# A change to a kernel

A Trainium2 kernel in raw Bass. Each change is traced through the code before it is run; then its result is given, and at the end why.

## The inputs

From the reference program:

~~~python
D_MODEL = 1024
BATCH = 1
SEQ = 1024
DEPTH = 1
MIX_W = D_MODEL
M_HEADS = 4
M_HEAD_DIM = MIX_W // (2 * M_HEADS)
M_W = M_HEADS * M_HEAD_DIM
M_CHUNK = 128
CONV_K = 5
N_GATE = 4 * M_HEADS
A_HEADS = 4
A_V_DIM = (MIX_W - M_W) // A_HEADS
A_NOPE = A_V_DIM
A_ROPE = A_NOPE // 2
A_W = A_HEADS * A_V_DIM
Q_LORA = 3 * D_MODEL // 8
KV_LORA = D_MODEL // 4
ROPE_BASE = 10000.0
Q_BLOCK = 128
N_GROUPS = 4
EXP_PER_GROUP = 8
N_EXPERTS = N_GROUPS * EXP_PER_GROUP
TOP_K = 2
D_EXPERT = D_MODEL // 2
MOE_BLOCK = 128
POS_OFFSET_MAX = 1024
LN_EPS = 1e-5
RMS_EPS = 1e-6
IN_SIZES = (M_W, M_W, M_W, M_W, N_GATE, Q_LORA, KV_LORA, A_ROPE)
N_IN = 4 * M_W + N_GATE + Q_LORA + KV_LORA + A_ROPE
kernel_name = 'hymba_mlstm_mla_hmoe_deepnorm_encoder'
_drawn_inputs = setup_inputs
def setup_inputs(seed: int = 0) -> dict:
    key = jax.random.key(seed)
    ks = iter(jax.random.split(key, 48))
    f32 = jnp.float32
    L, D = DEPTH, D_MODEL
    beta = (8.0 * DEPTH) ** -0.25
    def nrm(shape, scale):
        return scale * jax.random.normal(next(ks), shape, f32)
    x = nrm((BATCH, SEQ, D), 1.0)
    c = nrm((BATCH, D), 1.0)
    positions = (jnp.arange(SEQ, dtype=jnp.int32)[None, :]
                 + jax.random.randint(next(ks), (BATCH, 1), 0, POS_OFFSET_MAX, dtype=jnp.int32))
    fb = jnp.linspace(3.0, 6.0, M_HEADS, dtype=f32)
    zb = jnp.zeros((M_HEADS,), f32)
    gate_base = jnp.stack([zb, fb, zb, fb])
    return {
        'x': x,
        'c': c,
        'positions': positions,
        'w_ada': nrm((L, D, 6 * D), 0.5 * D ** -0.5),
        'b_ada': nrm((L, 6 * D), 0.02),
        'w_in': nrm((L, D, N_IN), D ** -0.5),
        'conv_w': nrm((L, CONV_K, 2 * M_W), CONV_K ** -0.5),
        'conv_b': nrm((L, 2 * M_W), 0.02),
        'gate_b': gate_base[None] + nrm((L, 4, M_HEADS), 0.1),
        'mh_norm_g': 1.0 + nrm((L, M_W), 0.02),
        'q_norm_g': 1.0 + nrm((L, Q_LORA), 0.02),
        'kv_norm_g': 1.0 + nrm((L, KV_LORA), 0.02),
        'w_uq': nrm((L, Q_LORA, A_HEADS * (A_NOPE + A_ROPE)), Q_LORA ** -0.5),
        'w_ukv': nrm((L, KV_LORA, A_HEADS * (A_NOPE + A_V_DIM)), KV_LORA ** -0.5),
        'attn_norm_g': 1.0 + nrm((L, A_W), 0.02),
        'w_out': nrm((L, MIX_W, D), beta * MIX_W ** -0.5),
        'ln1_g': 1.0 + nrm((L, D), 0.02),
        'ln1_b': nrm((L, D), 0.02),
        'w_rg': nrm((L, D, N_GROUPS), D ** -0.5),
        'b_rg': nrm((L, N_GROUPS), 0.01),
        'w_re': nrm((L, D, N_EXPERTS), D ** -0.5),
        'b_re': nrm((L, N_EXPERTS), 0.01),
        'w_gate': nrm((L, N_EXPERTS, D, D_EXPERT), D ** -0.5),
        'w_up': nrm((L, N_EXPERTS, D, D_EXPERT), D ** -0.5),
        'w_down': nrm((L, N_EXPERTS, D_EXPERT, D), beta * D_EXPERT ** -0.5),
        'ln2_g': 1.0 + nrm((L, D), 0.02),
        'ln2_b': nrm((L, D), 0.02),
    }
def setup_inputs(seed=0):
    import zlib
    import numpy as np
    out = dict(_drawn_inputs(seed))
    spreads = {}
    factors = {'conv_b': 8.0,
     'mh_norm_g': 22.0,
     'q_norm_g': 8.0,
     'kv_norm_g': 4.097,
     'attn_norm_g': 14.253,
     'b_rg': 8.0,
     'b_re': 5.828,
     'ln2_g': 7.73,
     'ln2_b': 7.83}
    for name, (base, spread) in spreads.items():
        noise = np.random.default_rng([zlib.crc32(name.encode()), seed]).standard_normal(out[name].shape)
        drawn = base * np.exp(spread * noise) if base else spread * noise
        out[name] = jnp.asarray(drawn.astype(out[name].dtype))
    for name, factor in factors.items():
        out[name] = (out[name] * factor).astype(out[name].dtype)
    return out
~~~

## The kernel

This version passes the check below. Parts that the changes do not touch are left out, as marked.

~~~python
from contextlib import ExitStack, contextmanager
import numpy as np
import concourse.bass as bass
from concourse import mybir
F32 = mybir.dt.float32
I32 = mybir.dt.int32
ALU = mybir.AluOpType
ACT = mybir.ActivationFunctionType
AX = mybir.AxisListType.X
P = 128
D = 1024
T = 1024
TT = T // P
KD = D // P
H = 4
HD = 128
# ... lines 17 to 24 left out
QSCALE = HD ** -0.5
# ... lines 26 to 69 left out
        self.eng, self.sem, self.n, self.off = eng, sem, 0, 0
# ... lines 71 to 90 left out
class Kernel:
# ... lines 92 to 98 left out
    def sem(self, name):
        self.live.append(self.nc.alloc_semaphore(name=name))
        return self.live[-1]
    def clear_semaphores(self, kept=()):
        self.nc.clear_and_free_semaphores([s for s in self.live if not any(s is k for k in kept)])
        self.nc.all_engine_barrier()
        self.live = list(kept)
# ... lines 106 to 112 left out
    def build(self):
        nc = self.nc
        with self.ctx:
            self.ps = self.ctx.enter_context(nc.psum_tensor("ps", [P, 8, 512], F32))
# ... lines 117 to 120 left out
            with ExitStack() as mix:
# ... lines 122 to 143 left out
                self.clear_semaphores(kept=[*self.s_gg, self.s_wkv])
# ... lines 145 to 158 left out
    def project_tokens(self):
        nc, ps, cst, mod = self.nc, self.ps, self.cst, self.mod
# ... lines 161 to 182 left out
        with ExitStack() as x, nc.Block() as block:
# ... lines 184 to 291 left out
            def _(act):
# ... lines 293 to 298 left out
                def partial(i):
# ... lines 300 to 303 left out
                    nc.scalar.copy(part[:, i % 2, 0:n], ps[:, 7, 0:n]).then_inc(s_part, 1)
# ... lines 305 to 307 left out
                def turned(t):
                    act.wait_ge(s_tr, t + 1)
                    nc.scalar.copy(self.uT[:, 0:4, t * P:(t + 1) * P], ps[:, 2 * t, :].rearrange("p (k t) -> p k t", k=4)).then_inc(s_ua, 1)
# ... lines 311 to 319 left out
                def latents(t):
                    act.wait_ge(s_g[3], t + 1)
                    nc.scalar.copy(self.ckv[:, t, :], ps[:, 5, 0:256])
                    nc.scalar.copy(self.kr[:, t, :], ps[:, 5, 256:320]).then_inc(s_e[3], 1)
                def first_latents(t):
                    at = first_at[t][3][1]
                    nc.scalar.copy(self.ckv[:, t, CKV2:KVL], ps[:, 5, at:at + KVL - CKV2])
                    nc.scalar.copy(self.kr[:, t, :], ps[:, 5, at + KVL - CKV2:at + 208]).then_inc(s_e[3], 1)
# ... lines 328 to 432 left out
    def project_channels(self, up):
        nc, ps = self.nc, self.ps
# ... lines 435 to 466 left out
        with ExitStack() as x, nc.Block() as block:
# ... lines 468 to 497 left out
            def _(sp):
# ... lines 499 to 528 left out
                with nc.allow_non_contiguous_dma("one sum to a chunk"):
# ... lines 530 to 595 left out
            def _(act):
# ... lines 597 to 608 left out
                for c in range(7):
# ... lines 610 to 613 left out
                    a.copy(raw[:, j, 2:T + 2], ps[:, 2 * j:2 * j + 2, :].rearrange("p a b -> p (a b)")).then_inc(s_raw[j], 1)
# ... lines 615 to 620 left out
                a.copy(raw[:, 1, 2:T // 2 + 2], ps[:, 2, :]).then_inc(s_lraw, 1)
# ... lines 622 to 627 left out
                a.copy(raw[:, 1, T // 2 + 2:T + 2], ps[:, 3, :]).then_inc(s_lraw, 1)
# ... lines 629 to 675 left out
                def convolved(c):
                    j = c % 2
                    dve.wait_ge(s_raw[j], c // 2 + 1)
                    if c > 1:
                        dve.wait_ge(s_act[j], c // 2)
                    ch.link(v.tensor_scalar(acc[:, j], raw[:, j, 0:T], cw[:, c, 0:1], cw[:, c, 5:6], ALU.mult, ALU.add))
                    for tap in range(1, 5):
                        op = v.scalar_tensor_tensor(out=acc[:, j], in0=raw[:, j, tap:tap + T], scalar=cw[:, c, tap:tap + 1],
                                                    in1=acc[:, j], op0=ALU.mult, op1=ALU.add)
                        if tap < 4:
                            ch.link(op)
                    op.then_inc(s_cv[j], 1)
                    dve.wait_ge(s_cv[j], c // 2 + 1)
                def convolved_last():
                    dve.wait_ge(s_act[1], 3)
                    for n, (t0, t1) in enumerate(SPLIT):
                        dve.wait_ge(s_lraw, n + 1)
                        part = acc[:, 1, t0:t1]
                        ch.link(v.tensor_scalar(part, raw[:, 1, t0:t1], cw[:, 7, 0:1], cw[:, 7, 5:6], ALU.mult, ALU.add))
                        for tap in range(1, 5):
                            op = v.scalar_tensor_tensor(out=part, in0=raw[:, 1, t0 + tap:t1 + tap], scalar=cw[:, 7, tap:tap + 1], in1=part,
                                                        op0=ALU.mult, op1=ALU.add)
                            if tap < 4:
                                ch.link(op)
                        op.then_inc(s_lcv, 1)
                        dve.wait_ge(s_lcv, n + 1)
                def columns():
                    dve.wait_ge(s_b, 1)
                    ch.link(v.tensor_copy(flat(bcol[:]), ps[:, 4, 0:64]))
                    ch.link(v.tensor_tensor(flat(self.acol[:]), flat(g2[:, 0]), flat(bcol[:]), ALU.subtract))
                    v.tensor_copy(ahc[:], self.acol[:].rearrange("p d c h -> p d h c")).then_inc(s_a, 1)
                def turned():
                    dve.wait_ge(s_at, 1)
                    v.tensor_copy(aT[:, 0:P], ps[0:64, 5, 0:P]).then_inc(s_atc, 1)
                    v.tensor_copy(aT[:, P:P + 1], ps[0:64, 5, P:P + 1]).then_inc(s_atc, 1)
                def maxima():
                    dve.wait_ge(s_rows, 48)
                    st = step[:].rearrange("h d c t -> h d (c t)")
                    v.tensor_tensor_scan(rows[:, 0, :], st[:, 0, :], rows[:, 0, :], 0.0, ALU.add, ALU.max).then_inc(s_M, 1)
                    v.tensor_tensor_scan(rows[:, 1, :][:, ::-1], st[:, 1, :][:, ::-1], rows[:, 1, :][:, ::-1], 0.0, ALU.add, ALU.max).then_inc(s_M, 1)
                def m_columns():
                    dve.wait_ge(s_mc, 1)
                    ch.link(v.tensor_copy(mcol[:, 1], ps[:, 6, 0:64].rearrange("p (d h c) -> p d c h", d=2, h=H)))
                    v.tensor_tensor(flat(mcol[:, 0]), flat(mcol[:, 1]), flat(bcol[:]), ALU.add).then_inc(s_mb, 1)
                def factors():
                    dve.wait_ge(s_mb2, 1)
                    ch.link(v.tensor_copy(mend[:].rearrange("p d q c h -> p (d q c h)"), ps[:, 7, 0:128]))
                    ch.link(v.memset(self.mext[:], 0.0))
                    ch.link(v.tensor_copy(self.mext[:, 0, 2:TT + 1, :], mend[:, 0, 0, 0:TT - 1, :]))
                    ch.link(v.tensor_copy(self.mext[:, 1, 1:TT, :], mend[:, 1, 0, 1:TT, :]))
                    for d in range(2):
                        ch.link(v.tensor_tensor(self.wg[:, d], self.acol[:, d], mend[:, d, 1], ALU.subtract))
                        op = v.tensor_tensor(self.dec[:, d], self.mext[:, d, 1:TT + 1, :], mend[:, d, 1], ALU.subtract)
                        if d == 0:
                            ch.link(op)
                    op.then_inc(s_f, 1)
                dve.wait_ge(s_cw, 96)
                convolved(0)
                columns()
                convolved(1)
                turned()
                convolved(2)
                convolved(3)
                maxima()
                convolved(4)
                convolved(5)
                m_columns()
                convolved(6)
                factors()
                convolved_last()
    def late_part(self, pool, ch, n, w):
        g = self.nc.gpsimd
        pool.wait_ge(self.s_lw[LATE_HOME[n]], 16 * LATE_HOME[:n + 1].count(LATE_HOME[n]))
        ch.link(g.tensor_tensor(w, w, self.ca[:].unsqueeze(2).to_broadcast([P, KD, PC]), ALU.mult))
        ch.link(g.tensor_tensor(w[:, 0:4, :], w[:, 0:4, :], w[:, 4:8, :], ALU.add))
        ch.link(g.tensor_tensor(w[:, 0:2, :], w[:, 0:2, :], w[:, 2:4, :], ALU.add))
        g.tensor_tensor(self.late_parts[:, n % AHEAD, :], w[:, 0, :], w[:, 1, :], ALU.add).then_inc(self.s_lpart, 1)
    def mlstm(self, up):
        nc, ps = self.nc, self.ps
        N = ("mm", "w", "a", "sc", "kt", "p", "kw", "q", "o", "cm", "h", "cn")
# ... lines 756 to 761 stand in the diff
        s_lpart = self.s_lpart
        w_ada = self.i["w_ada"].rearrange("(p k) n -> p k n", k=KD)
        self.hdir = self.uT[:].rearrange("p (d a) (c n) -> p d (a c) n", d=2, c=2)
        self.s_gg, self.s_wkv = [self.sem(f"lat_g_loaded{j}") for j in range(2)], self.sem("w_ukv_loaded")
        self.wkv = self.mod[:, 0:2, :]
        with ExitStack() as x, nc.Block() as block:
            sb = lambda n, s: self.sb(n, s, ctx=x)
            mb1, w, ab, p, q, kw = (sb(n, [P, 2, H, P]) for n in ("m_spread_odd", "W", "ab", "pT", "qs", "kw"))
            mb = [self.mb0, mb1]
            cst8 = sb("Caug", [P, 2, H, HD + 1])
            den = sb("den", [P, 2, H])
            hn = HD + 1
            w_late = [self.w_late0, sb("w_ada_late", [P, KD, PC])[:]]
            late_rows = [self.mod[:, 2, :], self.mod[:, 3, :], self.mod[:, 4, :], self.gate2[:]]
            late = lambda n: late_rows[n // 4][:, n % 4 * PC:(n % 4 + 1) * PC]
            HALVES = [(i, d) for i in range(TT) for d in range(2)]
            chunk = lambda i, d: i if d == 0 else TT - 1 - i
            cols = lambda i, d: slice(chunk(i, d) * P, (chunk(i, d) + 1) * P)
            @block.sync
            def _(sp):
                def modulation(n):
                    if n > AHEAD + 1:
                        sp.wait_ge(s_lpart, n - 1)
                    at = EARLY * 512 + n * PC
                    sp.dma_start(w_late[LATE_HOME[n]], w_ada[:, :, at:at + PC]).then_inc(s_lw[LATE_HOME[n]], 16)
                def maxima(i, d):
                    if i > 1:
                        sp.wait_ge(S["mm"][d], i - 1)
                        sp.wait_ge(S["a"][d], i - 1)
                    sp.dma_start(mb[i % 2][:, d], self.md[d][:, cols(i, d)].partition_broadcast(P)).then_inc(s_mb[d][i % 2], 16)
                def bias(r):
                    at = EARLY * 512 + r * D
                    sp.dma_start(late_rows[r], self.i["b_ada"][at:at + D].partition_broadcast(P)).then_inc(s_lb[r], 16)
                maxima(*HALVES[2])
                maxima(*HALVES[3])
                bias(0)
                modulation(AHEAD + 1)
                maxima(*HALVES[4])
                maxima(*HALVES[5])
                for k in range(len(HALVES) - 2):
                    if k + 6 < len(HALVES):
                        maxima(*HALVES[k + 6])
                    if k % 2 == 0 and 2 <= k <= 12:
                        modulation(AHEAD + 1 + k // 2)
                    if k % 4 == 1 and k // 4 < 3:
                        bias(k // 4 + 1)
                with nc.allow_non_contiguous_dma("gains with a channel to a partition"):
                    sp.dma_start(self.lat_g[:, 0:QL // P], self.i["q_norm_g"].rearrange("(k p) -> p k", p=P)).then_inc(self.s_gg[0], 16)
                    sp.dma_start(self.lat_g[:, QL // P:], self.i["kv_norm_g"].rearrange("(k p) -> p k", p=P)).then_inc(self.s_gg[1], 16)
                sp.wait_ge(s_lpart, len(HALVES) - 1)
                sp.dma_start(self.wkv, self.i["w_ukv"].rearrange("(k p) n -> p k n", p=P)).then_inc(self.s_wkv, 16)
            @block.gpsimd
            def _(pool):
                ch = Chain(pool, s_lsum)
                for n in range(AHEAD, len(HALVES)):
                    pool.wait_ge(s_ls, n - AHEAD + 1)
                    self.late_part(pool, ch, n, w_late[LATE_HOME[n]])
            @block.scalar
            def _(act):
                a = nc.scalar
                def decays(i, d):
                    c = chunk(i, d)
                    act.wait_ge(s_mb[d][i % 2], 16 * (i // 2 + 1))
                    if i > 0:
                        act.wait_ge(S["q"][d], i)
                    for h in range(H):
                        op = a.activation(ab[:, d, h, :], mb[i % 2][:, d, h, :], ACT.Exp, bias=self.mext[:, d, c + 1, h:h + 1], scale=-1.0)
                    op.then_inc(S["a"][d], 1)
                    act.wait_ge(S["mm"][d], i + 1)
                    for h in range(H):
                        op = a.activation(w[:, d, h, :], w[:, d, h, :], ACT.Exp, bias=self.acol[:, d, c, h:h + 1], scale=-1.0)
                    op.then_inc(S["w"][d], 1)
                def keys(i, d):
                    if i == TT - 1:
                        return
                    act.wait_ge(S["kt"][d], i + 1)
                    if i > 0:
                        act.wait_ge(S["cm"][d], i)
# ... lines 840 to 861 stand in the diff
                def key_turns(i, d):
                    if i == TT - 1:
                        return
                    if d == 1:
                        pe.wait_ge(S["kw"][0], i + 1)
                    elif i > 0:
                        pe.wait_ge(S["kw"][1], i)
                    for h in range(H):
                        m = t.transpose(ps[:, 2, h * P:(h + 1) * P], self.qkT[:, 4 + h, cols(i, d)], self.c(C_ID))
                    m.then_inc(S["kt"][d], 1)
                def outer(i, d):
                    c = chunk(i, d)
                    pe.wait_ge(S["p"][d], i + 1)
                    pe.wait_ge(S["q"][d], i + 1)
                    if i > 0:
                        pe.wait_ge(S["cn"][d], i)
                    if d == 1:
                        pe.wait_ge(S["h"][0], i + 1)
                    elif i > 0:
                        pe.wait_ge(S["h"][1], i)
                    for h in range(H):
                        o = ps[:, 3 + h // 2, (h % 2) * hn:(h % 2 + 1) * hn]
                        t.matmul(o, p[:, d, h, :], self.vaug[:, c, h, :], start=True, stop=False)
                        m = t.matmul(o, q[:, d, h, :], cst8[:, d, h, :], start=False, stop=True)
                    m.then_inc(S["o"][d], 1)
                def memory(i, d):
                    c = chunk(i, d)
                    if i == TT - 1:
                        return
                    pe.wait_ge(S["kw"][d], i + 1)
                    if d == 1:
                        pe.wait_ge(S["cn"][0], i + 1)
                    elif i > 0:
                        pe.wait_ge(S["cn"][1], i)
                    for h in range(H):
                        m = t.matmul(ps[:, 5 + h // 2, (h % 2) * hn:(h % 2 + 1) * hn], kw[:, d, h, :], self.vaug[:, c, h, :], start=True, stop=True)
                    m.then_inc(S["cm"][d], 1)
                def spread(n):
                    pe.wait_ge(s_lpart, n + 1)
                    if n > 0:
                        pe.wait_ge(s_late, n)
                    t.matmul(ps[:, 7, PC:2 * PC], self.c(C_ONE), self.late_parts[:, n % AHEAD, :], start=True, stop=True).then_inc(s_ls, 1)
                scores(0, 0)
                key_turns(0, 0)
                scores(0, 1)
                key_turns(0, 1)
                pe.wait_ge(s_c0, 1)
                for k, (i, d) in enumerate(HALVES):
                    outer(i, d)
                    memory(i, d)
                    if k + 2 < len(HALVES):
                        scores(*HALVES[k + 2])
                        key_turns(*HALVES[k + 2])
                    spread(k)
                self.keep_clocked(2, 3)
            @block.vector
            def _(dve):
                v = nc.vector
                ch = Chain(dve, s_v)
                po = ps[:, 3:5, 0:2 * hn].rearrange("p b (h e) -> p b h e", h=2)
                def masked(i, d):
                    dve.wait_ge(s_mb[d][i % 2], 16 * (i // 2 + 1))
                    if i > 0:
# ... lines 925 to 935 stand in the diff
                                           op0=ALU.mult, op1=ALU.mult).then_inc(S["q"][d], 1)
                def rows(i, d):
                    c = chunk(i, d)
                    dve.wait_ge(S["o"][d], i + 1)
                    den4 = den[:, d].rearrange("p (b h a) -> p b h a", b=2, a=1)
                    em4 = self.emm[:, d, c:c + 1, :].rearrange("p a (b h) -> p b h a", b=2)
                    ch.link(v.scalar_tensor_tensor(out=den4, in0=po[:, :, :, HD:hn], scalar=-1.0, in1=em4, op0=ALU.mult, op1=ALU.max))
                    ch.link(v.tensor_tensor(den4, den4, po[:, :, :, HD:hn], ALU.max))
                    ch.link(v.reciprocal(den[:, d], den[:, d]))
                    v.tensor_tensor(self.hdir[:, d, c:c + 1, :].rearrange("p a (b h e) -> p (a b) h e", b=2, h=2),
                                    po[:, :, :, 0:HD], den4.to_broadcast([P, 2, 2, HD]), ALU.mult).then_inc(S["h"][d], 1)
                def state(i, d):
                    if i == TT - 1:
                        return
                    dve.wait_ge(S["cm"][d], i + 1)
                    if i > 0:
                        dve.wait_ge(S["cn"][d], i)
                    for h in range(H):
                        op = v.scalar_tensor_tensor(out=cst8[:, d, h, :], in0=cst8[:, d, h, :], scalar=self.dec[:, d, chunk(i, d), h:h + 1],
                                                    in1=ps[:, 5 + h // 2, (h % 2) * hn:(h % 2 + 1) * hn], op0=ALU.mult, op1=ALU.add)
                    op.then_inc(S["cn"][d], 1)
                def modulated(k):
                    if k % 4 == 0:
                        dve.wait_ge(s_lb[k // 4], 16)
                    dve.wait_ge(s_ls, k + 1)
                    v.scalar_tensor_tensor(out=late(k), in0=ps[:, 7, PC:2 * PC], scalar=0.0 if k // 4 == 1 else 1.0, in1=late(k),
                                           op0=ALU.add, op1=ALU.add).then_inc(s_late, 1)
                masked(0, 0)
                masked(0, 1)
                v.memset(cst8[:], 0.0).then_inc(s_c0, 1)
                dve.wait_ge(s_c0, 1)
                weighted(0, 0)
                weighted(0, 1)
                masked(1, 0)
                for k, (i, d) in enumerate(HALVES):
                    if k > 0:
                        modulated(k - 1)
                    if k + 3 < len(HALVES):
                        masked(*HALVES[k + 3])
                    rows(i, d)
                    state(i, d)
                    if k + 2 < len(HALVES):
                        weighted(*HALVES[k + 2])
                modulated(len(HALVES) - 1)
    def attention(self):
        with ExitStack() as at:
            self.latent_projections(at)
            self.attend()
    def latent_projections(self, at):
        nc, ps = self.nc, self.ps
        s_w, s_wkv, s_gg, s_v = self.sem("w_uq_loaded"), self.s_wkv, self.s_gg, self.sem("lat_dve")
        s_n, s_kr, s_tr, s_cT, s_tre = (self.sem(n) for n in ("lat_normed", "kr_tile", "lat_transposed", "latT_ready", "krT_copied"))
        s_qn, s_kn, s_qr, s_va = (self.sem(n) for n in ("qn_product", "kn_product", "qr_product", "va_product"))
        s_qne, s_kne, s_qrot, s_vae, s_qrt, s_qrte = (self.sem(n) for n in ("qn_copied", "kn_copied", "qr_rotated", "va_copied", "qr_transposed", "qrT_copied"))
        self.qnT = self.sb("qnT", [P, TT + 1, H, P], ctx=at)
        self.qrT = self.sb("qrT", [P, TT + 1, 2, P], ctx=at)
        self.knT = self.sb("knT", [P, H, T], ctx=at)
        self.krT = self.sb("krT", [P, T], ctx=at)
        self.va = self.sb("va", [P, TT, H * HD], ctx=at)
        s_cen, s_sq, s_var, s_std = (self.sem(n) for n in ("mln_centred", "mln_squared", "mln_var", "mln_std"))
        NL = QL // P + KVL // P
        with ExitStack() as x, nc.Block() as block:
            wq = self.sb("w_uq", [P, QL // P, H * (HD + RO)], ctx=x)[:]
            wkv = self.wkv
            sq = self.sb("mln_sq", [P, H, HD], ctx=x)[:]
            sm = self.sb("mln_sum", [P, 2, H], ctx=x)
            by_head = lambda ap: ap.rearrange("p (h e) -> p h e", h=H)
            hf, hb, hm = (lambda t: by_head(self.hdir[:, 0, t, :])), (lambda t: by_head(self.hdir[:, 1, t, :])), (lambda t: by_head(self.hm[:, t, :]))
            bc = lambda ap: ap.unsqueeze(2).to_broadcast([P, H, HD])
            gg = self.lat_g
            tn = self.sb("lat_tile", [P, QL + KVL + 2 * RO], ctx=x)
            cT = self.sb("latT", [P, 2, NL, P], ctx=x)
            qr = self.sb("qr_tile", [P, H, RO], ctx=x)
            tmp = self.sb("qr_tmp", [P, H, 32], ctx=x)
            @block.sync
            def _(sp):
                sp.dma_start(wq, self.i["w_uq"].rearrange("(k p) n -> p k n", p=P)).then_inc(s_w, 16)
            @block.gpsimd
            def _(pool):
                nc.gpsimd.memset(self.qnT[:, TT:TT + 1], 0.0)
# ... lines 1016 to 1071 left out
            def _(act):
# ... lines 1073 to 1075 left out
                def key_tile(t):
                    act.wait_ge(s_tr, t + 1)
                    a.copy(tn[:, QL + KVL:].rearrange("p (a b c) -> p a b c", a=1, b=2), self.kr2[:, bass.ds(t, 1)]).then_inc(s_kr, 1)
                def turned(t, j):
# ... lines 1080 to 1083 left out
                    a.copy(self.krT[:, bass.ds(t * P, P)], ps[:, NL // 4, (NL % 4) * P:(NL % 4 + 1) * P]).then_inc(s_tre, 1)
                def copies(t):
                    act.wait_ge(s_qn, t + 1)
                    a.copy(self.qnT[:, bass.ds(t, 1)], ps[:, 2, :].rearrange("p (a h t) -> p a h t", a=1, h=H)).then_inc(s_qne, 1)
                    act.wait_ge(s_va, t + 1)
                    a.copy(self.va[:, bass.ds(t, 1), :], ps[:, 5, :].rearrange("p (a n) -> p a n", a=1)).then_inc(s_vae, 1)
                    act.wait_ge(s_qrt, t + 2)
                    a.copy(self.qrT[:, bass.ds(t, 1)], ps[:, 6, 0:2 * P].rearrange("p (a b t) -> p a b t", a=1, b=2)).then_inc(s_qrte, 1)
# ... lines 1092 to 1167 left out
    def attend(self):
        nc, ps = self.nc, self.ps
        s_q, s_S, s_nm, s_p, s_t, s_td, s_ta, s_o, s_oe, s_v = (self.sem(n) for n in (
            "q_tile", "pair_scores", "neg_max", "probs", "probs_turned", "pT_dve", "pT_act", "attn_out", "attn_copied", "att_dve"))
        with ExitStack() as x, nc.Block() as block:
# ... lines 1173 to 1226 left out
            def _(act):
                a = nc.scalar
                a.copy(qs[:], self.qnT[:, 0])
                a.copy(qrs[:], self.qrT[:, 0]).then_inc(s_q, 1)
# ... lines 1231 to 1234 left out
                def turned(n, j):
                    act.wait_ge(s_t, n + 1)
                    if j == 0:
                        a.copy(pT[:, 0, 4:8, :], ps[:, 5, :].rearrange("p (k t) -> p k t", k=4)).then_inc(s_ta, 1)
                    else:
                        a.copy(pT[:, 1].rearrange("p k t -> p (k t)"), ps[:, 4:6, :].rearrange("p a b -> p (a b)")).then_inc(s_ta, 1)
                with act.Fori(0, TT) as t:
                    for g in range(2):
# ... lines 1243 to 1246 left out
                        if g == 0:
                            act.wait_ge(s_S, t * 2 + 2)
                            a.copy(qs[:], self.qnT[:, bass.ds(t + 1, 1)].rearrange("p a h t -> p (a h) t"))
                            a.copy(qrs[:], self.qrT[:, bass.ds(t + 1, 1)].rearrange("p a h t -> p (a h) t")).then_inc(s_q, 1)
# ... lines 1251 to 1284 left out
    def output_projection(self):
        nc, ps, mod = self.nc, self.ps, self.mod
# ... lines 1287 to 1294 left out
        with ExitStack() as x, nc.Block() as block:
# ... lines 1296 to 1333 left out
            def _(act):
# ... lines 1335 to 1339 left out
                def turned(t):
                    for half in range(2):
# ... lines 1342 to 1344 left out
                        a.copy(hT[:, t % 2, 4 * half:4 * half + 4, :].rearrange("p k t -> p (k t)"), ps[:, half, :]).then_inc(s_hT, 1)
# ... lines 1346 to 1351 left out
                def u2_turned(t):
                    for half in range(2):
# ... lines 1354 to 1356 left out
                        a.copy(uT[:, 4 * half:4 * half + 4].rearrange("p k t -> p (k t)"), ps[:, 4 + half, :]).then_inc(s_uT, 1)
                def logits(t):
                    act.wait_ge(s_l, t + 1)
                    a.copy(self.lg[:, t, :], ps[:, 6, 0:NG + E]).then_inc(s_le, 1)
# ... lines 1361 to 1487 left out
    def experts(self):
        nc, ps, ctx = self.nc, self.ps, self.ctx
# ... lines 1490 to 1514 left out
        with ExitStack() as x, nc.Block() as block:
# ... lines 1516 to 1784 left out
            def _(act):
# ... lines 1786 to 1796 left out
                a.copy(xT[:].rearrange("p k t -> p (k t)"), ps[:, 0:2, :].rearrange("p a b -> p (a b)")).then_inc(s_xT, 1)
                act.wait_ge(s_lxt, 1)
                a.copy(xlT[:].rearrange("p k t -> p (k t)"), ps[:, 7, 0:KD * LC]).then_inc(s_lxT, 1)
                with turns(act, n) as b:
# ... lines 1801 to 1804 left out
                    a.copy(xT[:].rearrange("p k t -> p (k t)"), ps[:, 0:2, :].rearrange("p a b -> p (a b)")).then_inc(s_xT, 1)
# ... lines 1806 to 1809 left out
                    a.copy(xlT[:].rearrange("p k t -> p (k t)"), ps[:, 0, 0:KD * LC]).then_inc(s_lxT, 1)
# ... lines 1811 to 1986 left out
~~~

## The check

Each version is built for the chip and then run in the instruction-level simulator with its race detector on. The run must end, and the outputs must be finite and agree with the reference within bounds. A version can fail by a data race, a semaphore race, a deadlock, NaN or inf, wrong values, a read of memory that it has not written, or a refusal by the build. The simulator fills memory that was never written with NaN and refuses most reads of bytes that still belong to an earlier tile. The race detector takes semaphore waits and drains, with what follows from them, as order. Queue order serves between TensorE's matmuls and transposes, except in the row-tile case below; on another engine it does not order a compute instruction's write after an earlier compute instruction's read, whatever the distance. It also counts as data races, when nothing orders them, two engines on one PSUM bank and 32-partition quadrant, reads included; two matmuls from different row tiles of one tiling mode into one bank and quadrant; and two Pool instructions in which different Q7 cores both read or both write the same 16 partitions, the cores being counted from each operand's start partition. A wait on an engine's compute instruction covers its earlier compute instructions. Most reads of SBUF or PSUM bytes last written under another tensor's name are refused, padding included.

## Change 1, to the kernel above

~~~diff
--- before.py
+++ after.py
@@ -756,6 +756,7 @@
         S = {n: [self.sem(f"ml_{n}{d}") for d in range(2)] for n in N}
         s_mb = self.s_mb
         s_v, s_c0 = self.sem("ml_dve"), self.sem("ml_state0")
+        s_keep = [self.sem(f"ml_scores_kept{d}") for d in range(2)]
         s_lw = self.s_lw
         s_lb = [self.sem(f"b_ada_late_loaded{r}") for r in range(4)]
         s_lsum, s_ls, s_late = (self.sem(n) for n in ("late_sums", "late_spread", "late_ready"))
@@ -840,22 +841,33 @@
                     for h in range(H):
                         op = a.mul(kw[:, d, h, :], ps[:, 2, h * P:(h + 1) * P], self.wg[:, d, chunk(i, d), h:h + 1])
                     op.then_inc(S["kw"][d], 1)
+                def kept(i, d):
+                    if i >= TT // 2:
+                        return
+                    act.wait_ge(S["p"][d], i + 1)
+                    a.copy(self.hdir[:, 1 - d, chunk(i, d), :], ps[:, d, :]).then_inc(s_keep[d], 1)
                 decays(0, 0)
                 keys(0, 0)
                 decays(0, 1)
                 keys(0, 1)
                 decays(1, 0)
+                kept(0, 0)
                 for k in range(len(HALVES)):
                     if k + 3 < len(HALVES):
                         decays(*HALVES[k + 3])
                     if k + 2 < len(HALVES):
                         keys(*HALVES[k + 2])
+                    if k + 1 < len(HALVES):
+                        kept(*HALVES[k + 1])
             @block.tensor
             def _(pe):
                 t = nc.tensor
                 def scores(i, d):
+                    if i >= TT // 2:
+                        return
                     if i > 0:
                         pe.wait_ge(S["p"][d], i)
+                        pe.wait_ge(s_keep[d], i)
                     for h in range(H):
                         m = t.matmul(ps[:, d, h * P:(h + 1) * P], self.qkT[:, 4 + h, cols(i, d)], self.qkT[:, h, cols(i, d)], start=True, stop=True)
                     m.then_inc(S["sc"][d], 1)
@@ -925,11 +937,16 @@
                         dve.wait_ge(S["p"][d], i)
                     v.tensor_tensor(w[:, d], mb[i % 2][:, d], self.c((C_MFW, C_MBW)[d]).unsqueeze(1).to_broadcast([P, H, P]), ALU.add).then_inc(S["mm"][d], 1)
                 def weighted(i, d):
-                    dve.wait_ge(S["sc"][d], i + 1)
+                    if i < TT // 2:
+                        dve.wait_ge(S["sc"][d], i + 1)
+                        kq = ps[:, d, :]
+                    else:
+                        dve.wait_ge(s_keep[1 - d], TT - i)
+                        kq = self.hdir[:, d, chunk(i, d), :]
                     dve.wait_ge(S["w"][d], i + 1)
                     if i > 0:
                         dve.wait_ge(S["o"][d], i)
-                    v.scalar_tensor_tensor(out=p[:, d], in0=ps[:, d, :].rearrange("p (h t) -> p h t", h=H), scalar=QSCALE, in1=w[:, d],
+                    v.scalar_tensor_tensor(out=p[:, d], in0=kq.rearrange("p (h t) -> p h t", h=H), scalar=QSCALE, in1=w[:, d],
                                            op0=ALU.mult, op1=ALU.mult).then_inc(S["p"][d], 1)
                     dve.wait_ge(S["a"][d], i + 1)
                     v.scalar_tensor_tensor(out=q[:, d], in0=self.qkT[:, 0:H, cols(i, d)], scalar=QSCALE, in1=ab[:, d],
~~~

### Trace

1. The diff, hunk by hunk.
 - Semaphores: `s_keep` adds two, `ml_scores_kept0/1`.
 - ScalarE: `kept(i, d)` waits on `S["p"][d]`, copies PSUM bank d into `self.hdir[:, 1 - d, chunk(i, d), :]` and increments `s_keep[d]`. It is called once after `decays(1, 0)`, then as `kept(*HALVES[k + 1])`.
 - TensorE: `scores` returns for i >= 4 and otherwise also waits `s_keep[d] >= i`.
 - VectorE: `weighted` reads bank d for i < 4. After that it waits `s_keep[1 - d] >= TT - i` and reads `hdir[:, d, chunk(i, d), :]`.

2. Shapes and legality. `self.hdir` is `uT` viewed with d=2, eight chunks and 512 columns, so a slice is [P, 512] fp32. `ps[:, d, :]` is [P, 512] fp32. ScalarE may read PSUM and write SBUF, and VectorE may read either. `kq.rearrange("p (h t) -> p h t", h=H)` gives [P, 4, 128] in both branches. In the later branch both tensor inputs are in SBUF and span all 128 partitions, so they start in one quadrant. No SBUF tensor is added.

3. Are the kept values the right ones? `scores` multiplies `qkT[:, 4 + h, cols(i, d)]` by `qkT[:, h, cols(i, d)]`, which depends on d only through the chunk. Mask and decay enter through `w[:, d]`, and `QSCALE` enters in `weighted`, so the bank holds raw products.
 - i=0, d=0: chunk 0 is stored in hdir[1, 0]. Its reader has chunk(i', 1) = 0, so i' = 7, which waits `s_keep[0] >= 1`.
 - i=3, d=1: chunk 4 is stored in hdir[0, 4]. Its reader is (4, 0), which waits `s_keep[1] >= 4`, the fourth copy.
 - i=3, d=0: chunk 3 is stored in hdir[1, 3]. Its reader is (4, 1), which waits `s_keep[0] >= 4`.
 - Reader (7, 0) takes chunk 7, stored by (0, 1), and waits `s_keep[1] >= 1`.
 All eight later halves find their chunk, and the copy is fp32 to fp32.

4. Does `rows` overwrite a kept slice too early, or a copy overwrite a result? `rows(i, d)` writes hdir[d, chunk(i, d)]. For i < 4 that is hdir[0, 0..3] and hdir[1, 7..4]. The copies fill hdir[1, 0..3] and hdir[0, 7..4], so the two sets are disjoint. For i >= 4, `rows` overwrites the slice that `weighted(i, d)` read. Queue order on VectorE does not suffice for that write after read. However, `rows` waits `S["o"][d] >= i + 1`, and `outer` waited `S["p"][d] >= i + 1`, which the reading instruction itself increments. The chain closes it. The write after the ScalarE copy is ordered by the `s_keep` wait ahead of the read.

5. Could the earlier start of writes hit a live `uT`? The copies write hdir[1, 0] and hdir[0, 7] soon after the block begins. No printed instruction of this method reads `uT` except through `hdir`, and the previous phase's block and its semaphore clearing stand before it. The operands that this method uses throughout (`w_late`, `mb`, `mod`, `wg`) have their own names. The allocations are left out.

6. PSUM banks 0 and 1. For half (i, d), TensorE writes bank d, VectorE reads it after `sc`, and ScalarE reads it after `S["p"][d] >= i + 1`, so the two readers never meet. The next write, `scores(i + 1, d)`, waits both `p >= i + 1` and `s_keep[d] >= i + 1`. The last writes are for i=3, and nothing in the loop writes the bank afterwards. `keep_clocked` is unprinted. It comes after `outer(4, ...)`, whose p waits follow VectorE's waits for `s_keep` 4 in both directions, so even a write to these banks would follow the copies.

7. Is there a cycle at the start? ScalarE runs decays(0,0), keys(0,0), decays(0,1), keys(0,1), decays(1,0), kept(0,0). decays(1,0) needs `q[0] >= 1` and `mm[0] >= 2`, both from VectorE's prologue: weighted(0,0), weighted(0,1), masked(1,0). weighted(0,1) needs only the first scores and decays(0,1). kept(0,0) therefore runs without TensorE's loop, and scores(1,0) at TensorE k=0 proceeds. At ScalarE k=0, decays(1,1) needs masked(1,1), which VectorE issues first in its k=0. keys(1,0) needs key_turns(1,0) and memory(0,0) from TensorE k=0. Then kept(0,1) runs, and TensorE k=1 needs it for scores(1,1).

8. A middle trip, k=6, where the source changes. VectorE runs modulated(5), masked(4,1), rows(3,0), state(3,0), weighted(4,0), the last waiting `s_keep[1] >= 4`. ScalarE k=6 is decays(4,1), keys(4,0), kept(3,1).
 - decays(4,1) needs masked(4,1), which precedes weighted(4,0), and `q[1] >= 4` from VectorE k=5.
 - keys(4,0) needs key_turns(4,0) and cm[0] >= 4 from TensorE k=6. Those need kw[1] >= 4 from ScalarE k=5 and cn[1] >= 3 from VectorE k=5. TensorE's outer(3,0) before them needs p and q from VectorE k=4.
 - kept(3,1) needs p[1] >= 4 from VectorE k=5.
 None of these needs weighted(4,0), so there is no cycle. weighted(4,1) at k=7 uses kept(3,0), issued at ScalarE k=5. The last reader, (7,1), needs count 1, long reached.

9. Waits removed with the skipped work. For i >= 4 VectorE loses the `sc` wait and TensorE loses `p >= i` in `scores`.
 - Rewriting `p` and `q` is still covered by `S["o"][d] >= i`, attached to the last matmul reading them.
 - Reads of `w` and `ab` are covered by `S["w"]` and `S["a"]`.
 - `outer` waits p, q, cn and h itself, and `key_turns` waits kw for bank 2.
 - `state` rewrites `cst8` after cm[d] >= i + 1, which lies behind outer(i, d) on TensorE. The Trainium skill's TensorE page states that matmuls start and complete in program order.
 - `S["sc"][d]` stops at 4, and its only waiter stops at i + 1 = 4.

10. Semaphore counts. `s_keep[d]` has one incrementing engine and four increments, and the thresholds are 1 to 4. The index never asks for 5, because TT - i <= 4 when i >= 4. Both come from `self.sem`, so they enter the live list.

11. Weighing. The riskiest new access is the VectorE read of hdir[0, 4] in weighted(4,0), closely behind its copy. `dve.wait_ge(s_keep[1 - d], TT - i)` closes it, and the `p`/`o` chain closes the later overwrite by `rows`. Bank reuse is closed by the added TensorE wait. No fault was found, and the forecast is that the version passes; the residual doubt is the unprinted allocations.

Verdict before the run: it passes the check (chance of passing: 93 in 100).

### Result

The version passed the check. It also gave the right result on a Trainium2 chip.

## Why change 1 passed

A near version failed with a data race:

~~~text
PsumBankConflict: PSUM bank conflict (core 0): DVE READ(ps) and the earlier Activation READ(ps) both use PSUM bank 0, partitions 0-31, and nothing orders them: the earlier instruction is Activation instruction #109 and engine DVE is only synchronized with Activation instructions through #104.
Prior Instruction I-1639 : ACT TensorCopy wait:S[ml_sc0]>=1 out=[dt.float32@uT_set+4096:[[8192, 128], [1, 512]]] in=[dt.float32@ps_set:[[4096, 128], [1, 512]]]  update:S[ml_scores_kept0]++1
[cut]
~~~

From that version to this one:

~~~diff
--- before.py
+++ after.py
@@ -845,13 +845,12 @@
                     if i >= TT // 2:
                         return
-                    act.wait_ge(S["sc"][d], i + 1)
+                    act.wait_ge(S["p"][d], i + 1)
                     a.copy(self.hdir[:, 1 - d, chunk(i, d), :], ps[:, d, :]).then_inc(s_keep[d], 1)
                 decays(0, 0)
                 keys(0, 0)
-                kept(0, 0)
                 decays(0, 1)
                 keys(0, 1)
-                kept(0, 1)
                 decays(1, 0)
+                kept(0, 0)
                 for k in range(len(HALVES)):
                     if k + 3 < len(HALVES):
@@ -859,5 +858,6 @@
                     if k + 2 < len(HALVES):
                         keys(*HALVES[k + 2])
-                        kept(*HALVES[k + 2])
+                    if k + 1 < len(HALVES):
+                        kept(*HALVES[k + 1])
             @block.tensor
             def _(pe):
~~~

The weakest place is bank d while i < 4, because two engines now read it: VectorE in `weighted` and ScalarE in `kept`. The deciding rule stands in the check's terms and on the Trainium skill's PSUM page: two engines on one bank and quadrant at the same time collide, read against read included.

`act.wait_ge(S["p"][d], i + 1)` closes it. The VectorE instruction that reads the bank makes that increment itself, so the copy starts after the read has completed. On the other side, `pe.wait_ge(s_keep[d], i)` holds the next `scores` until the copy is done, and the next VectorE read waits for `sc`.

The near version waited only for `S["sc"][d]`, the signal that also releases VectorE. Its message names the copy into `uT_set+4096`, which is hdir[1, 0], so `kept(0, 0)`, against a VectorE read of bank 0, likely `weighted(0, 0)`. VectorE was synchronized through #104, likely the last W exponential of `decays(0, 0)`. The four multiplications of `keys(0, 0)` and then the copy, #109, follow it.

The calls moved as well, and the printed waits do not show that the new wait needed this. With the calls in their old places, the printed order shows no cycle through the wait for `p` either. `decays(1, 0)` now precedes `kept(0, 0)`, and the later calls run one half behind. In these places each `kept(i, d)` also follows `decays(i + 1, d)`, whose wait for `S["q"][d] >= i + 1` already lies behind the VectorE read. Step 7's order shows no cycle.

The trace in hindsight. Step 6 decided it: `kept` waits for the increment of the VectorE reader, and the added TensorE wait guards the bank's reuse. The recounted trips in steps 3, 7 and 8 hold: chunk 4 comes from (3, 1), chunk 3 from (3, 0), and `kept(3, 1)` is issued at ScalarE k=6.

Step 5 rested in part on left-out lines. Its words "its semaphore clearing stand before it" have no printed support; the one printed clearing keeps `self.s_gg` and `s_wkv`, which `mlstm` creates. Step 6 likewise did not see `keep_clocked`. The pass settles for the simulator that neither the early writes into `uT` nor that call races, and the chip run gave right values.

To carry over. When a second engine is given a read of a PSUM bank, check that one reader waits for the other reader's completion and not merely for the producer, and that the next write into the bank waits for both. Then trace the engine order again for a cycle through the new wait.
